# A change to a kernel

A Trainium2 kernel in Tile. Each change is traced through the code before it is run; then its result is given, and at the end why.

## The inputs

From the reference program:

~~~python
D_MODEL = 2048
BATCH = 1
SEQ = 256
DEPTH = 1
GRID_W = 64
CTX_LEN = 256
HEAD_DIM = 128
MIX_WIDTH = D_MODEL
ATT_HEADS = MIX_WIDTH // 2 // HEAD_DIM
KV_HEADS = ATT_HEADS // 4
GROUP = ATT_HEADS // KV_HEADS
M_HEADS = (MIX_WIDTH - ATT_HEADS * HEAD_DIM) // HEAD_DIM
ATT_Q_W = ATT_HEADS * HEAD_DIM
KV_W = KV_HEADS * HEAD_DIM
M_W = M_HEADS * HEAD_DIM
N_GATES = 4 * M_HEADS
PROJ_WIDTH = ATT_Q_W + 2 * KV_W + 4 * M_W + N_GATES
SPLIT_POINTS = (ATT_Q_W, ATT_Q_W + KV_W, ATT_Q_W + 2 * KV_W, ATT_Q_W + 2 * KV_W + 2 * M_W,
                ATT_Q_W + 2 * KV_W + 3 * M_W, ATT_Q_W + 2 * KV_W + 4 * M_W)
AXIS_DIM = HEAD_DIM // 2
ROPE_THETA = 10000.0
Q_BLOCK = 128
MLSTM_CHUNK = 64
CONV_K = 5
D_FF = 256 * ((8 * D_MODEL // 3 + 255) // 256)
N_MOD = 9
RMS_EPS = 1e-6
kernel_name = 'hybrid_gqa_mlstm_macaron_dit_layer'
_drawn_inputs = setup_inputs
def setup_inputs(seed: int = 0) -> dict:
    key = jax.random.key(seed)
    ks = jax.random.split(key, 20)
    D = D_MODEL
    nrm = lambda k, shape, scale: jax.random.normal(k, shape, jnp.float32) * scale
    f_bias = jnp.linspace(3.0, 6.0, M_HEADS, dtype=jnp.float32)
    gate_sel = jnp.array([0.0, 1.0, 0.0, 1.0], jnp.float32)
    gate_b = (nrm(ks[16], (DEPTH, 4, M_HEADS), 0.1)
              + gate_sel[None, :, None] * f_bias[None, None, :]).reshape(DEPTH, N_GATES)
    return {
        'x': nrm(ks[0], (BATCH, SEQ, D), 1.0),
        'c': nrm(ks[1], (BATCH, D), 1.0),
        'ctx': nrm(ks[2], (BATCH, CTX_LEN, D), 1.0),
        'c_ctx': nrm(ks[3], (D,), 1.0),
        'w_mod': nrm(ks[4], (DEPTH, D, N_MOD * D), 0.5 * D ** -0.5),
        'b_mod': nrm(ks[5], (DEPTH, N_MOD * D), 0.02),
        'g_norm': 1.0 + nrm(ks[6], (DEPTH, 3, D), 0.02),
        'w_ffn1_up': nrm(ks[7], (DEPTH, D, 2 * D_FF), D ** -0.5),
        'w_ffn1_down': nrm(ks[8], (DEPTH, D_FF, D), D_FF ** -0.5),
        'w_ffn2_up': nrm(ks[9], (DEPTH, D, 2 * D_FF), D ** -0.5),
        'w_ffn2_down': nrm(ks[10], (DEPTH, D_FF, D), D_FF ** -0.5),
        'w_in': nrm(ks[11], (DEPTH, D, PROJ_WIDTH), D ** -0.5),
        'q_gain': 1.0 + nrm(ks[12], (DEPTH, HEAD_DIM), 0.02),
        'k_gain': 1.0 + nrm(ks[13], (DEPTH, HEAD_DIM), 0.02),
        'conv_w': nrm(ks[14], (DEPTH, CONV_K, 2 * M_W), CONV_K ** -0.5),
        'conv_b': nrm(ks[15], (DEPTH, 2 * M_W), 0.02),
        'gate_b': gate_b,
        'm_gain': 1.0 + nrm(ks[17], (DEPTH, M_W), 0.02),
        'w_out': nrm(ks[18], (DEPTH, MIX_WIDTH, D), MIX_WIDTH ** -0.5),
        'g_final': 1.0 + nrm(ks[19], (D,), 0.02),
    }
def setup_inputs(seed=0):
    import zlib
    import numpy as np
    out = dict(_drawn_inputs(seed))
    spreads = {}
    factors = {'b_mod': 3.204,
     'g_norm': 8.0,
     'q_gain': 8.0,
     'k_gain': 8.0,
     'conv_b': 64.0,
     'm_gain': 64.0,
     'g_final': 8.395,
     'conv_w': 4.446}
    for name, (base, spread) in spreads.items():
        noise = np.random.default_rng([zlib.crc32(name.encode()), seed]).standard_normal(out[name].shape)
        drawn = base * np.exp(spread * noise) if base else spread * noise
        out[name] = __import__('jax').numpy.asarray(drawn.astype(out[name].dtype))
    for name, factor in factors.items():
        out[name] = (out[name] * factor).astype(out[name].dtype)
    return out
~~~

## The kernel

This version passes the check below. Parts that the changes do not touch are left out, as marked.

~~~python
from contextlib import ExitStack
import numpy as np
import concourse.bass as bass
import concourse.tile as tile
from concourse import mybir
from concourse._compat import with_exitstack
F32 = mybir.dt.float32
F32R = mybir.dt.float32r
BF16 = mybir.dt.bfloat16
FP8 = mybir.dt.float8e5
AF = mybir.ActivationFunctionType
ALU = mybir.AluOpType
AX = mybir.AxisListType
PSUM = bass.MemoryType.PSUM
DRAM = bass.MemoryType.DRAM
P = 128
D = 2048
KT = D // P
T = 256
HD = 128
NH = 8
NKV = 2
GRID_W = 64
D_FF = 256 * ((8 * D // 3 + 255) // 256)
NF = D_FF // P
NPRE = 3
# ... lines 27 to 32 stand in the diff
EPS = 1e-6
ISQ = HD ** -0.5
CTX, LAT = 0, 1
PAIRS = (((0, 0), (0, 1), (1, 1)), ((0, 0), (1, 0), (1, 1)))
AQ0, AK0, AV0, MQ0, MK0, MV0, MO0, GT0 = 0, 1024, 1280, 1536, 2560, 3584, 4608, 5632
@with_exitstack
def tile_layer(ctx: ExitStack, tc: tile.TileContext, I: dict, out: bass.AP):
    nc = tc.nc
    pool = lambda **k: tc.tile_pool(**k)
    cst = ctx.enter_context(pool(name="cst", bufs=1))
    wp = ctx.enter_context(pool(name="wp", bufs=2))
# ... lines 44 to 46 left out
    dr = ctx.enter_context(pool(name="dr", bufs=1, space=DRAM))
    edge = ctx.enter_context(pool(name="edge", bufs=1, side="right"))
    edge.tile([P, 56], F32, name="edge")
    def bank():
        return ps["mm"].tile([P, 512], F32, tag="mm", name="mm")
    def tbank():
        return ps["tr"].tile([P, 512], F32, tag="tr", name="tr")
    class Pinned:
        def __init__(self, engine):
            self.engine = engine
        def __getattr__(self, name):
            def issue(*a, **k):
                ins = getattr(self.engine, name)(*a, **k)
                tc.keep_in_program_order(ins)
# ... lines 61 to 68 left out
    def triangle(out, src, d):
        nc.gpsimd.affine_select(out=out, in_=src, pattern=[[d, P]], compare_op=ALU.is_ge, fill=0.0, base=0, channel_multiplier=-d)
    triangle(ident, ones, 1)
    triangle(ident, ident, -1)
    vecs = cst.tile([P, 9 * KT + 3 * KT + 16 * 5 + 16], F32, name="vecs")
    bmT = vecs[:, 0:144].rearrange("p (c k) -> p c k", c=9)
    gnT = vecs[:, 144:192].rearrange("p (c k) -> p c k", c=3)
    cwT = vecs[:, 192:272].rearrange("p (m j) -> p m j", j=5)
    cbT = vecs[:, 272:288]
    def raw_tile(n=2048):
        t = wp.tile([P, 2048], F32, tag="raw", name="raw", bufs=3)
        return t if n == 2048 else t[:, :n]
    def split(raw, n=2048):
        half = n // 2
        parts = []
        for h in range(2):
            hi = wp.tile([P, 1024], F32R, tag="hi", name="hi", bufs=4)[:, :half]
            lo = wp.tile([P, 1024], F32R, tag="lo", name="lo", bufs=4)[:, :half]
            src = raw[:, h * half : (h + 1) * half]
            nc.scalar.activation(hi, src, AF.Copy)
            vector[0].tensor_tensor(lo, src, hi.bitcast(F32), op=ALU.subtract)
            parts.append((hi, lo))
        def at(w):
            h, o = divmod(w.start, half)
            return tuple(x[:, o : o + w.stop - w.start] for x in parts[h])
        return at
    beside = {"load": iter(()), "part": iter(())}
    def load_split(src, n=2048):
        raw = raw_tile(n)
        nc.sync.dma_start(raw, src)
        wt = split(raw, n)
        next(beside["load"], None)
        return wt
    def mm3(out_ap, sh, sl, mh, ml, first, last, skip=False):
        tensor[0].matmul(out_ap, sh, mh, start=first, stop=False, skip_group_check=skip)
        tensor[0].matmul(out_ap, sh, ml, start=False, stop=False, skip_group_check=skip)
        tensor[0].matmul(out_ap, sl, mh, start=False, stop=last, skip_group_check=skip)
# ... lines 106 to 113 left out
    def normalised(x, ss4, act=False):
        s1 = sm.tile([P, 1], F32, tag="s1", name="s1")
        nc.vector.tensor_reduce(s1, ss4, axis=AX.X, op=ALU.add)
        r = rsqrt_mean(s1, D)
        if act:
            nc.scalar.activation(x, x, AF.Copy, scale=r)
        else:
            nc.vector.tensor_scalar(x, x, r, None, op0=ALU.mult)
    def sumsq4(x):
        ss4 = sm.tile([P, 4], F32, tag="ss4", name="ss4", bufs=4)
        for cb in range(NCB):
            sumsq(ss4[:, cb : cb + 1], x[:, cb * CB : (cb + 1) * CB])
        return ss4
    class Conditions:
        def __init__(self, half, load, at):
            self.half, self.load, self.at = half, load, at
    sm.tile([P, 16], F32, name="smpad", bufs=1)
    cc = sm.tile([32, P], F32, tag="gr", name="cc")
    tc.keep_in_program_order(nc.sync.dma_start(cc, I["cc"]))
    nc.scalar.activation(cc, cc, AF.Silu)
# ... lines 134 to 136 left out
    mod_rows = {i: dr.tile([2, D], F32, name=f"mod{i}") for i in (2, 5, 8)}
    mT = cst.tile([P, 9, 2, KT, 2], F32, name="mT")
    ccd = dr.tile([2, D], F32, name="ccd")
    def conditions(cB, h0, h1, seqs=(CTX, LAT)):
        for s in seqs:
            nc.sync.dma_start(cB[s], ccd[s, h0 * 1024 : h1 * 1024].partition_broadcast(P))
    def mod_half(raw, cB, junk, i, seqs, kt, h):
        for s in seqs:
            ins = nc.vector.scalar_tensor_tensor(junk() if junk else raw, raw, 1.0, cB[s], op0=ALU.mult, op1=ALU.mult, accum_out=mT[:, i, s, kt, h : h + 1], **({"saturate": False} if junk else {}))
            tc.keep_in_program_order(ins)
# ... lines 147 to 151 left out
    def mod_items(items, load, raws, n_raws, cB, junk, pace, half=None):
        waits = 0
        done = 0
        late, ahead = [], []
        def step():
            if late and late[0][0] <= done:
                mod_rows_out(*late.pop(0)[1:])
        def fetch(i, kt, h):
            raw = raws()
            load(raw, I["w_mt"][i - 2, kt, :, h * 1024 : (h + 1) * 1024])
            ahead.append(raw)
        for item in items[:n_raws]:
            fetch(*item)
        for n, (i, kt, h) in enumerate(items):
            if cB.half(h) != half:
                half = cB.half(h)
                cB.load(half)
                waits += WAIT
            while done < np.interp(n, *zip((0, 0), *pace)) + waits:
                done += 1
                step()
                yield
            seqs = (CTX, LAT) if i < 5 else (LAT,)
            mod_half(ahead.pop(0), cB.at(h), junk, i, seqs, kt, h)
# ... lines 176 to 180 left out
        while late:
            done += 1
            step()
# ... lines 184 to 186 left out
    def mod_late(sp, i0, i1, pace):
        cB = sp.tile([P, 1024], F32, name="cBl", bufs=1)
        cond = Conditions(lambda h: h, lambda h: conditions({LAT: cB}, h, h + 1, (LAT,)), lambda h: {LAT: cB})
        raws = lambda: sp.tile([P, 1024], F32, tag="sraw", name="sraw", bufs=2)
        return mod_items(half_items(i0, i1), nc.sync.dma_start, raws, 2, cond, None, pace)
    class Beside:
        def __init__(self, sp, i0, i1, early, n_early, pace):
# ... lines 194 to 201 left out
            for x in early:
                self.fetch(x, True, nc.gpsimd)
        def fetch(self, x, early, queue):
            if self.asked >= (self.n_early if early else len(self.items)):
                return
            i, kt, h = self.items[self.asked]
            pin(queue.dma_start(x, I["w_mt"][i - 2, kt, :, h * 1024 : (h + 1) * 1024]))
            self.slots[self.asked] = x, early
            self.asked += 1
        def one(self):
            i, kt, h = self.items[self.n]
            x, early = self.slots[self.n]
            mod_half(x, {LAT: self.cB}, None, i, (LAT,), kt, h)
            self.due.append((self.done + 1, self.n))
            self.n += 1
        def finish(self, n):
            i, kt, h = self.items[n]
            x, early = self.slots.pop(n)
            self.fetch(x, early, nc.sync)
            left[i] -= 1
            if not left[i]:
                self.late += [(self.done + 2, i, s, v) for s, v in mod_end(i, (LAT,))]
        def close_early(self):
            while self.n < self.n_early:
                self.one()
            while self.due:
                self.finish(*self.due.pop(0)[1:])
        def steps(self):
            half = None
            while self.n < len(self.items) or self.due or self.late:
                while self.n < len(self.items):
                    h = self.items[self.n][2]
                    if h != half:
                        half = h
                        conditions({LAT: self.cB}, h, h + 1, (LAT,))
                        self.waits += WAIT
                    if self.done < np.interp(self.n, *zip((0, 0), *self.pace)) + self.waits:
                        break
                    self.one()
                yield
                self.done += 1
                for x in [x for x in self.due if x[0] <= self.done]:
                    self.due.remove(x)
                    self.finish(*x[1:])
                if self.late and self.late[0][0] <= self.done:
                    mod_rows_out(*self.late.pop(0)[1:])
    def pin(ins):
        tc.keep_in_program_order(ins)
    def mod_end(i, seqs):
        n, q = divmod(i, 3)
        cols = []
        for s in seqs:
            dst = (SH, SC)[q][:, n, s, :] if q < 2 else sm.tile([P, KT], F32, tag="gv", name="gv")
            mod_sum(dst, i, s, slice(0, KT))
            if q == 1:
                scale_of(n, s, slice(0, KT))
            elif q == 2:
                cols.append((s, dst))
        return cols
    def mod_rows_out(i, s, v):
        pg = tbank()
        tc.keep_in_program_order(nc.tensor.transpose(pg[:KT, :P], v, ident))
# ... lines 264 to 266 left out
    def gate_bc(gp, i, s, cb, bufs=2):
        g = gp.tile([P, CB], F32, tag="gate", name="gate", bufs=bufs)
        nc.sync.dma_start(g, mod_rows[i][s, cb * CB : (cb + 1) * CB].partition_broadcast(P))
        return g
    scratch = []
    def to_hT(xs, n, s, hhi, hlo, c0, ks=range(KT)):
        for k0 in ks[::2]:
            tb = tbank()
            for kk in range(2):
                for t in range(2):
                    k = k0 + kk
                    tensor[0].transpose(tb[:, kk * 256 + t * P : kk * 256 + (t + 1) * P], xs[t][:, k * P : (k + 1) * P], ident)
            affine_split(tb.rearrange("p (k c) -> p k c", k=2), n, ((k0, s), (k0 + 1, s)), hhi[:, k0 : k0 + 2, c0 : c0 + 256], hlo[:, k0 : k0 + 2, c0 : c0 + 256])
            yield
    def affine_split(src, n, pairs, hh, hl):
        h = scratch[-1].tile([P, 2, 256], F32, tag="h", name="h", bufs=2)
        for kk, (k, s) in enumerate(pairs):
            sc, sh = SC[:, n, s, k : k + 1], SH[:, n, s, k : k + 1]
            nc.scalar.activation(hh[:, kk, :], src[:, kk, :], AF.Identity, scale=sc, bias=sh)
            if kk:
                vector[0].tensor_scalar(h[:, kk, :], src[:, kk, :], sc, sh, op0=ALU.mult, op1=ALU.add)
            else:
                nc.scalar.activation(h[:, kk, :], src[:, kk, :], AF.Identity, scale=sc, bias=sh)
        vector[0].tensor_tensor(hl, h, hh.bitcast(F32), op=ALU.subtract)
    def steps(it, n=1):
        for _ in range(n):
            next(it, None)
    def drain(it):
        for _ in it:
            pass
    def weave(main, side, every=1, skip=0):
        for n, _ in enumerate(main):
            if n >= skip and (n - skip) % every == every - 1:
                next(side, None)
    def products(wup, pre, k0, k1, hhi, hlo, early=False):
        n = (k1 - k0) * P
        most = min(2 * NPRE, 2048 // n // 2 * 2)
        def load(u0):
            nu = min(most, 2 * NPRE - u0)
            raw = raw_tile(n * nu)
            tc.keep_in_program_order(
                nc.sync.dma_start(
                    raw.rearrange("p (u c) -> p u c", u=nu),
                    wup[u0 // 2 : (u0 + nu) // 2, :, :, k0 * P : k1 * P].rearrange("f a p c -> p (f a) c"),
                )
            )
            return raw, nu
        ahead = load(0)
        if early:
            wt = split(ahead[0], n * ahead[1])
        yield
        for u0 in range(0, 2 * NPRE, most):
            raw, nu = ahead
            if u0 or not early:
                wt = split(raw, n * nu)
            if u0 + most < 2 * NPRE:
                ahead = load(u0 + most)
            for u in range(nu):
                b = pre[(u0 + u) // 2][u % 2]
                for k in range(k0, k1):
                    w = slice(u * n + (k - k0) * P, u * n + (k - k0 + 1) * P)
                    mm3(b, *wt(w), hhi[:, k, :], hlo[:, k, :], k == 0, k == KT - 1)
                yield
    xsrc = {CTX: I["ctx"], LAT: I["x"]}
    x1d = dr.tile([T, D], F32, name="x1d")
    x2d = dr.tile([T, D], F32, name="x2d")
    hcm = pool(name="hp", bufs=1, side="right")
    hpool = hcm.__enter__()
# ... lines 335 to 342 stand in the diff
        nc.tensor.transpose(pc[:, :32], cc, ident[:32, :32])
        nc.vector.tensor_copy(cP[:, :, 0:2], pc[:, :32].rearrange("p (s k) -> p k s", s=2))
        xs0 = {}
        vector[0], tensor[0] = Pinned(nc.vector), Pinned(nc.tensor)
        cB = st.tile([P, 2, D], F32, name="cB")
        junk = st.tile([P, 1024], BF16, name="junkv")
        def diagonal(s):
            m = raw_tile()[:32]
            m3 = m.rearrange("p (k c) -> p k c", k=KT)
            vector[0].tensor_tensor(
                m3, cc.unsqueeze(1).to_broadcast([32, KT, P]), ident[:32, s * KT : (s + 1) * KT].unsqueeze(2).to_broadcast([32, KT, P]), op=ALU.mult
            )
            return m
        def spread(s, m):
            for q in range(4):
                b = pre[q // 2][q % 2]
                w = slice(q * CB, (q + 1) * CB)
                tensor[0].matmul(b, ones[:32, :], m[:, w], start=True, stop=True)
                if s:
                    nc.scalar.activation(cB[:, s, w], b, AF.Copy)
                else:
                    vector[0].tensor_copy(cB[:, s, w], b)
        def x_tile(s, t, shared=False):
            x = xs0[s, t]
            ss4 = sm.tile([P, 4], F32, tag="ss4", name="ss4", bufs=4)
            for cb in range(NCB):
                if not (shared and cb % 2):
                    sumsq(ss4[:, cb : cb + 1], x[:, cb * CB : (cb + 1) * CB])
                else:
                    xc = x[:, cb * CB : (cb + 1) * CB]
                    vector[0].scalar_tensor_tensor(junk[:, :CB], xc, 1.0, xc, op0=ALU.mult, op1=ALU.mult, accum_out=ss4[:, cb : cb + 1])
            s1 = sm.tile([P, 1], F32, tag="s1", name="s1")
            vector[0].tensor_reduce(s1, ss4, axis=AX.X, op=ALU.add)
            r = rsqrt_mean(s1, D)
            for c in (slice(0, 256), slice(256, D)):
                vector[0].tensor_scalar(x[:, c], x[:, c], r, None, op0=ALU.mult)
        first_tb = pre[-1][-1]
# ... lines 380 to 404 stand in the diff
        def mod_sums(i, k0, k1, last=iter(())):
            n = (k1 - k0) * P
            nk = 2048 // n
            b = tbank()[:, :n]
            for g in range(KT // nk):
                if g == KT // nk - 1:
                    steps(last)
                raw = mod_unit()
                for j in range(nk):
                    k = nk * g + j
                    q = 32 * (j % 4)
                    tensor[0].matmul(
                        b[q : q + 32, :], cP[:, k, :], raw[:, j * n : (j + 1) * n], start=k < 4, stop=k >= KT - 4, tile_position=(0, q), skip_group_check=True
                    )
                yield
            row = st.tile([P, 256], F32, tag="row", name="row", bufs=3)[:, :n]
            nc.scalar.activation(row, b, AF.Copy)
            turns.append((i, k0, k1, row))
        def biased(i, k0, k1):
            dst = (SH, SC)[i][:, 0, :, k0:k1]
            vector[0].tensor_tensor(dst, dst, bmT[:, i, k0:k1].unsqueeze(1).to_broadcast([P, 2, k1 - k0]), op=ALU.add)
        def mod_turned():
            for i, k0, k1, row in turns:
                p2 = tbank()[:, : (k1 - k0) * P]
                for j in range(k1 - k0):
                    tensor[0].transpose(p2[:, j * P : (j + 1) * P], row[:, j * P : (j + 1) * P], ident)
                vector[0].tensor_reduce(
                    (SH, SC)[i][:, 0, :, k0:k1], p2.rearrange("p (k j x) -> p x k j", j=4, x=32)[:, 0:2], axis=AX.X, op=ALU.add
# ... lines 433 to 449 stand in the diff
                            junk.bitcast(FP8), raw, 1.0, cB[:, s, :], op0=ALU.mult, op1=ALU.mult, accum_out=SH[:, 0, s, k0 : k0 + 1], saturate=False
                        )
                    biased(0, k0, k0 + 1)
            mod_turned()
# ... lines 454 to 459 stand in the diff
                    for s in (CTX, LAT):
                        for t in range(2):
                            x_turned(k0, s, t, tb)
                x_scaled(k0, tb)
            else:
                for s in (CTX, LAT):
                    drain(to_hT([xs0[s, 0], xs0[s, 1]], 0, s, hhi, hlo, 256 * s, range(k0, k1)))
            drain(prods)
            prods = following
            if k1 == KT:
                nc.sync.dma_start(ccd.rearrange("s (k p) -> (s k) p", p=P), cc)
        drain(prods)
        vector[0], tensor[0] = nc.vector, nc.tensor
    hidd = [dr.tile([P, 4, FB, P], F32, name=f"hid{n}") for n in range(NF // FB)]
    NB = NF // FB
# ... lines 475 to 481 left out
    def hid_load(n, raw):
        nc.sync.dma_start(raw, hidd[n].rearrange("p t j c -> p (t j c)"))
    def pinned(ins):
        tc.keep_in_program_order(ins)
    def split_to(dst, src):
        if len(src.shape) == 3:
            dst = dst.rearrange("p a (s c) -> p a s c", s=2)
        pinned(nc.scalar.activation(dst[:, 0], src, AF.Copy))
        pinned(nc.vector.tensor_tensor(dst[:, 1], src, dst[:, 0].bitcast(F32), op=ALU.subtract))
    def quarters(raw):
        v = raw.rearrange("p (s t c) -> p s t c", s=2, t=2)
        return [v[:, :, t, :] for t in range(2)]
    def hid_slot(tag):
        return [x.rearrange("p s k c -> p (s k c)") for x in form(tag, "hid")]
    chcm = pool(name="ch", bufs=1)
    chp = chcm.__enter__()
    chain_ = [chp.tile([P, 2048], F32, name=f"chain{c}") for c in range(2)]
    accum = lambda dst, src: nc.gpsimd.dma_start(dst, src, accum_op=ALU.add)
    with pool(name="f1u", bufs=1) as f1u:
        junk8 = sm.tile([P, 512], BF16, tag="junk", name="junk8", bufs=1).bitcast(FP8)
        cBh = f1u.tile([P, 2, 1024], F32, name="cBh")
        def sraw():
# ... lines 504 to 531 stand in the diff
        quarter = lambda t, kh: [x[:, :, t, 8 * kh : 8 * kh + 8, :] for x in hv]
        a11, a12, a21, a22 = quarter(0, 0), quarter(0, 1), quarter(1, 0), quarter(1, 1)
        s3 = a21
        def token_forms():
            sub = lambda o, x, y: nc.vector.tensor_tensor(o, x, y, op=ALU.subtract)
            neg_sub = lambda o, x, y: nc.vector.scalar_tensor_tensor(o, x, -1.0, y, op0=ALU.mult, op1=ALU.subtract)
            def parts(s, x):
                return x[0][:, s].bitcast(F32), x[1][:, s].bitcast(F32)
            def put(dst, s, v):
                nc.scalar.activation(dst[0][:, s], v, AF.Copy)
                sub(dst[1][:, s], v, dst[0][:, s].bitcast(F32))
# ... lines 543 to 572 left out
        steps(forms, 2)
        turn = []
        def turned():
            if not turn:
                return
            n, t, ca = turn.pop(0)
            tb = tbank()
            for j in range(FB):
                nc.tensor.transpose(tb[:, j * P : (j + 1) * P], ca[:, j * P : (j + 1) * P], ident)
            stg = chp.tile([P, CB], F32, tag="stg", name="stg")
            nc.scalar.activation(stg, tb, AF.Copy, scale=-1.0)
# ... lines 584 to 591 stand in the diff
            def p1(s):
                ca[s] = ca_tile()
                nc.scalar.activation(ca[s], X[s], AF.Copy)
            def c11(s):
                add(ca[s], Z[s], ca[s])
                nc.scalar.activation(ca[s], ca[s], AF.Silu)
            def kept(s):
                cy[s] = f1u.tile([P, CB], F32, tag="cy", name="cy", bufs=2)
                nc.scalar.activation(cy[s], Y[s], AF.Copy)
            def p35(s):
                cb[s] = c12_tile()
                nc.scalar.activation(cb[s], Y[s], AF.Copy)
            def c12(s):
                add(cb[s], X[s], cb[s])
                mul(ca[s], ca[s], cb[s])
                turn.append((n, 2 * s, ca[s]))
            def c22(s):
                add(cy[s], X[s], cy[s])
                ca[s] = ca_tile()
                nc.scalar.activation(ca[s], X[s], AF.Copy)
            def c21(s):
                add(ca[s], Y[s], ca[s])
                nc.scalar.activation(ca[s], ca[s], AF.Silu)
                mul(ca[s], ca[s], cy[s])
                turn.append((n, 2 * s + 1, ca[s]))
            def chained(ab, c):
                return lambda q: accum(chain_[q], part(n, ab, c + q))
            def again(q):
                if n + 1 < NB:
                    first_chain(n + 1, q)
                else:
                    nc.sync.dma_start(chain_[q], I["w_dn1"][0, 2 * q])
            def loaded(q):
                ra[q] = raw_tile()
                nc.sync.dma_start(ra[q], part(n, 1, 2 + q))
                return ra[q]
            def plain(q):
                r = raw_tile()
# ... lines 630 to 632 left out
            order = (
# ... lines 634 to 636 left out
                (s4, loaded, Y, False, lambda q: accum(ra[q], part(n, 1, q)), p35),
                (s2, held, X, False, chained(0, 2), c12),
# ... lines 639 to 641 left out
            for m, (a, src, dst, fresh, then, use) in enumerate(order):
                if fresh:
                    dst.update({s: bank() for s in range(2)})
                for q in range(2):
                    wt = split(src(q))
                    if then:
                        then(q)
                    after(2 * m + q)
                    for s in range(2):
                        for j in range(4):
                            k = 4 * q + j
                            hi, lo = a[0][:, s, k, :], a[1][:, s, k, :]
                            mm3(dst[s], hi, lo, *wt(slice(j * CB, (j + 1) * CB)), fresh and k == 0, k == 7, True)
                        if q and use:
                            use(s)
                        elif not s:
                            turned()
        halves = [cBh[:, q, :] for q in range(2)]
# ... lines 660 to 665 stand in the diff
                cond.load(0)
            if step == 7:
                drain(forms)
            if step > 7:
                steps(side)
        def last_steps(step):
            if step not in (6, 7, 8, 9):
                steps(side)
            if step == 6:
                raws.extend(hid_slot("n"))
            if step in (6, 8):
                hid_load(step // 2 - 3, raws[step // 2 - 3].bitcast(F32))
            if step == 10:
                place0.extend(x.rearrange("p (a c) -> p a c", a=2) for x in hid_slot("s"))
            if step in (11, 12):
                split_to(place0[step - 11], quarters(raws[step - 11].bitcast(F32))[0])
        raws, place0 = [], []
        quad(1, first_steps)
        for n in range(2, NB - 1):
            quad(n, lambda step: steps(side))
# ... lines 686 to 692 left out
    scratch.append(f1)
    acc = f1.tile([P, 4, D], F32, name="acc", bufs=1)
    ss1 = {}
    col = lambda t, cb: acc[:, t, cb * CB : (cb + 1) * CB]
    sums = [hpool.tile([P, 4, 2, 1024], F32R, tag=g, name=f"sums{g}") for g in ("hh", "hl")]
    place = {g: sums[q // 4][:, q % 4] for q, g in enumerate(("a11", "a12", "n1", "s4", "s2", "s3", "a22"))}
    def two(name):
        return f1.tile([P, 2, CB], F32, tag="two", name=name)
# ... lines 701 to 709 left out
    def last_split(h):
        if not hid10:
            hid10.extend(hid_slot("s"))
        w = slice(h * 1024, (h + 1) * 1024)
        pinned(nc.scalar.activation(hid10[0][:, w], raws[0][:, w], AF.Copy))
# ... lines 715 to 735 left out
    def both_gates(cb, seqs=(CTX, LAT)):
        g = two("gate")
        for s in seqs:
            nc.sync.dma_start(g[:, s, :], mod_rows[2][s, cb * CB : (cb + 1) * CB].partition_broadcast(P))
        return g
    LAST = [(CTX, cb) for cb in (1, 3, 0, 2)] + [(LAT, cb) for cb in (2, 0, 3, 1)]
    last_gates = []
    def last_gate(i):
        if i % 4 in (0, 2) and len(last_gates) < 4:
            g = two("gate")
            last_gates.extend((g[:, 0, :], g[:, 1, :]))
        if i < len(LAST):
            s, cb = LAST[i]
            nc.sync.dma_start(last_gates[i % 4], mod_rows[2][s, cb * CB : (cb + 1) * CB].partition_broadcast(P))
    NP = (NB - 1) // 2
    def pair(p):
        X, Y, Z, ra = {}, {}, {}, {}
        gates = None
        w = lambda m, cb: I["w_dn1"][2 * p + m, cb]
        def put(t, cb, b, first=False):
            if first and p == 0:
                nc.scalar.activation(col(t, cb), b, AF.Copy)
            else:
                nc.vector.tensor_tensor(col(t, cb), col(t, cb), b, op=ALU.add)
        def through_gate(t, cb):
# ... lines 761 to 764 left out
            accum(col(t, cb), xsrc[s][tt * P : (tt + 1) * P, cb * CB : (cb + 1) * CB])
# ... lines 766 to 774 left out
        def c12(c, s):
# ... lines 776 to 784 left out
        def loaded(m, cb):
            raw = raw_tile()
            nc.sync.dma_start(raw, w(m, cb))
            return raw
        def again(c):
            if p + 1 < NP:
                nc.sync.dma_start(chain_[c], I["w_dn1"][2 * p + 2, 2 * c])
        def b22(c):
            ra[c] = loaded(1, 2 * c + 1)
            return ra[c]
        held = lambda c: chain_[c]
        GATES = {0: 0, 1: 2, 4: 1, 5: 3, 11: 0, 12: 2}
        ahead, used = [], {}
        order = (
            ("a11", held, X, True, lambda c: accum(chain_[c], w(0, 2 * c + 1)), c11x),
            ("a12", lambda c: loaded(1, 2 * c), Z, True, None, c11z),
            ("n1", held, Y, True, lambda c: accum(chain_[c], w(1, 2 * c + 1)), p5),
            ("s4", b22, Y, False, lambda c: accum(ra[c], w(0, 2 * c + 1)), p35),
            ("s2", held, X, False, lambda c: accum(chain_[c], w(1, 2 * c)), c12),
# ... lines 804 to 807 left out
        for m, (g, src, dst, fresh, then, use) in enumerate(order):
            a = place0[m] if p == 0 and m < 2 else place[g]
            for c in range(2):
                wt = split(src(c))
                if then:
                    then(c)
                for x in todo.get(2 * m + c, "").split():
                    if x.startswith("raw"):
# ... lines 816 to 818 left out
                if p == NP - 1:
                    if (2 * m + c) in GATES:
                        ahead.append(both_gates(GATES[2 * m + c]))
# ... lines 822 to 824 left out
                    if m in (1, 4, 6):
                        gates = used[c] = ahead.pop(0)
                    elif m == 5:
                        gates = used[c]
                for s in range(2):
                    if fresh:
                        dst[c, s] = tbank() if c and dst is not X else bank()
                    for j in range(FB):
                        k = slice((FB * s + j) * P, (FB * s + j + 1) * P)
                        mm3(dst[c, s], a[:, 0, k], a[:, 1, k], *wt(slice(j * CB, (j + 1) * CB)), fresh and j == 0, j == FB - 1, True)
# ... lines 835 to 837 left out
    def block_products(b, wt, t):
        for j in range(FB):
            w = slice((FB * t + j) * P, (FB * t + j + 1) * P)
            mm3(b, hid10[0][:, w], hid10[1][:, w], *wt(slice(j * CB, (j + 1) * CB)), j == 0, j == FB - 1)
    hhi = hpool.tile([P, KT, 512], F32R, tag="hh", name="hhi")
    hlo = hpool.tile([P, KT, 512], F32R, tag="hl", name="hlo")
    def adaln(s):
        for t in range(2):
            x = acc[:, 2 * s + t, :]
            normalised(x, ss1[2 * s + t], s == LAT and t)
        yield
        yield from to_hT([acc[:, 2 * s, :], acc[:, 2 * s + 1, :]], 1, s, hhi, hlo, 256 * s)
    def last1():
        norm = iter(())
        kept = {}
        for s in (CTX, LAT):
            for i, (_, cb) in [(i, x) for i, x in enumerate(LAST) if x[0] == s]:
                n = i % NCB
                c = slice(cb * CB, (cb + 1) * CB)
                wt = kept.pop(cb, None) or load_split(I["w_dn1"][NB - 1, cb])
                if s == CTX and n >= NCB - 2:
                    kept[cb] = wt
                last_gate(i + 2)
                g = last_gates[i % 4]
                for t in range(2 * s, 2 * s + 2):
                    b = bank()
                    block_products(b, wt, t)
                    a = acc[:, t, c]
                    y = chp.tile([P, CB], F32, tag="stg", name="y")
                    half_gated(y, b, g)
                    nc.vector.tensor_tensor(a, a, y, op=ALU.add)
                    if s == LAT:
# ... lines 870 to 873 left out
                    steps(norm, (1, 0, 0, 0, 2, 2, 2, 2)[2 * n + t % 2])
# ... lines 875 to 879 left out
    def products_of(bs, wt, n, ks, toks):
        for j, k in enumerate(ks):
            w = slice(j * n, (j + 1) * n)
            for t in toks:
                tt = slice(t * P, (t + 1) * P)
                mm3(bs[t], hhi[:, k, tt], hlo[:, k, tt], *wt(w), k == 0, k == KT - 1)
            next(beside["part"], None)
            yield
    def project(name, n, toks, bs):
        bs.update({t: bank()[:, :n] for t in toks})
        for g in range(4):
            wt = load_split(I[name][g], 4 * n)
            yield from products_of(bs, wt, n, range(4 * g, 4 * g + 4), toks)
    b_c = {t: bank()[:, :256] for t in range(4)}
    parts = [load_split(I["w_c"][g]) for g in range(2)]
    for s in (CTX, LAT):
        for g, wt in enumerate(parts):
            weave(products_of(b_c, wt, 256, range(8 * g, 8 * g + 8), (2 * s, 2 * s + 1)), norm1, 1, 0 if g else 4)
# ... lines 898 to 900 left out
    with ExitStack() as mx:
# ... lines 902 to 908 left out
        nc.sync.dma_start(gb, I["gate_b"].partition_broadcast(P))
        gt = one([P, 4, 32], "gt")
        v1 = {s: one([P, 2, NH, 130], f"v1{s}", tag="v1l" if s else "slotA") for s in (CTX, LAT)}
        for s in (CTX, LAT):
            nc.gpsimd.memset(v1[s][:, :, :, 128:130], 1.0)
        def ev_mv(h0, c0, bs):
            for t, b in bs.items():
# ... lines 916 to 919 left out
                nc.scalar.activation(v1[s][:, tt, h0 : h0 + nh, 0:HD], b[:, c0:].rearrange("p (h d) -> p h d", d=HD), AF.Copy)
# ... lines 921 to 923 left out
        beside["part"] = mods.steps()
# ... lines 925 to 936 left out
        negMd = dr.tile([NH, 2, T], F32, name="negMd")
        def gates():
# ... lines 939 to 945 left out
            pb = tbank()
# ... lines 947 to 955 left out
            for d in range(2):
                pu = tbank()
# ... lines 958 to 960 left out
                pu = tbank()
# ... lines 962 to 995 left out
            ph = tbank()
# ... lines 997 to 1000 left out
            pm = tbank()
# ... lines 1002 to 1015 left out
        def conv(b, ch, ns):
            y = m1.tile([P, 512], F32, tag="cy", name="cy", bufs=3)[:, : ns * T]
# ... lines 1018 to 1020 left out
            for j in (0, 1, 3, 4):
                o = j - 2
                src = slice(max(o, 0), T + min(o, 0))
# ... lines 1024 to 1042 left out
        def channels(name, h, N, b):
            wt = load_split(I[name][h])
# ... lines 1045 to 1057 left out
        st = states()
# ... lines 1059 to 1144 left out
        rope = m1.tile([P, 2, 2, P], F32, tag="cy", name="rope", bufs=3)
# ... lines 1146 to 1163 left out
            sq = m1.tile([P, 512], F32, tag="cy", name="sq", bufs=3)[:, : nh * HD]
# ... lines 1165 to 1168 left out
            xn = m1.tile([P, 512], F32, tag="cy", name="xn", bufs=3)[:, : nh * HD]
# ... lines 1170 to 1223 left out
        for n, _ in enumerate(project("w_q0", 512, (2, 3), bq[0])):
# ... lines 1225 to 1277 left out
                sq = m1.tile([P, 512], F32, tag="cy", name="msq", bufs=3)
# ... lines 1279 to 1301 left out
        for n, _ in enumerate(project("w_o1", 512, (2, 3), bo[1])):
# ... lines 1303 to 1310 left out
        for n, _ in enumerate(project("w_q1", 512, (2, 3), bq[1])):
# ... lines 1312 to 1346 left out
        def out_proj(cb, gs, bs):
            bs.extend(bank() for _ in range(2))
            for n, g in enumerate(gs):
                wt = load_split(I["w_out"][cb, g])
# ... lines 1351 to 1408 left out
        for cb in range(NCB):
            bs = []
            weave(out_proj(cb, (1,), bs), xT)
            if cb == NCB - 1:
                pre = [[bank()[:, : T + 2], bank()[:, : T + 2]] for _ in range(NPRE)]
                prods = products(I["w_up2"], pre, 0, 4, h2hi, h2lo)
# ... lines 1415 to 1437 left out
        for q in range(NCB):
            if q:
                prods = products(I["w_up2"], pre, 4 * q, 4 * q + 4, h2hi, h2lo)
# ... lines 1441 to 1448 left out
    with f2x:
# ... lines 1450 to 1457 left out
        def tail(pab, f, hids):
            sh = sm.tile([P, 2], F32, tag="den", name="shift", bufs=4)
            for i in range(2):
                nc.vector.tensor_copy(sh[:, i : i + 1], pab[i][:, T : T + 1])
            sa = sab_tile()[:, :T]
            nc.vector.tensor_tensor(sa, pab[0][:, :T], rB, op=ALU.mult)
            nc.scalar.activation(sa, sa, AF.Silu, bias=sh[:, 0:1])
            b = sab_tile()[:, :T]
            nc.vector.tensor_tensor(b, pab[1][:, :T], rB, op=ALU.mult)
            nc.vector.scalar_tensor_tensor(sa, b, sh[:, 1:2], sa, op0=ALU.add, op1=ALU.mult)
            split_hid(hids, f, sa)
# ... lines 1469 to 1471 left out
        for f in range(NPRE, FB):
            pab = []
            for ab in range(2):
                wt = load_split(I["w_up2"][f, ab])
# ... lines 1476 to 1479 left out
            sa = sab_tile()[:, :T]
# ... lines 1481 to 1541 left out
        def turned():
            if not turn:
                return
            n, t, sa, sign = turn[0]
# ... lines 1546 to 1562 left out
        def wait_turn(n, t, sa, sign):
            turn.append((n, t, sa, sign))
            turn.sort(key=lambda x: x[:2])
        def ca_tile():
            return f2b.tile([P, CB], F32, tag="ca", name="ca")
        def quad(n):
# ... lines 1569 to 1583 left out
            def c12():
# ... lines 1585 to 1602 left out
            def loaded(q):
# ... lines 1604 to 1620 left out
            for m, (a, src, dst, fresh, then, use) in enumerate(order):
                for q in range(2):
                    if q == 0 and fresh:
                        B[dst] = psx.tile([P, 512], F32, tag=dst, name=dst)
                    wt = split(src(q))
# ... lines 1626 to 1633 left out
        def up(n):
            sab = []
            for ab in range(2):
                bs = [bank() for _ in range(2)]
                for u in range(4):
                    wt = load_split(part(n, ab, u))
# ... lines 1640 to 1662 left out
        def down(n):
            assert (n, 1) in done or not n
            for cb in range(NCB):
                wt = load_split(I["w_dn2"][n, cb])
# ... lines 1667 to 1690 left out
        def before_final():
            drain(beside["load"])
# ... lines 1693 to 1702 left out
        for u, _ in enumerate(units()):
# ... lines 1704 to 1715 left out
        def last2():
            parts = []
            for cb in range(NCB):
# ... lines 1719 to 1721 left out
                raw = raw_tile()
# ... lines 1723 to 1812 left out
def kernel(**inputs):
# ... lines 1814 to 1817 left out
    I = {k[3:]: nc.dram_tensor(k, v.shape, mybir.dt.from_np(v.dtype), kind="ExternalInput").ap() for k, v in arrays.items()}
# ... lines 1819 to 1823 left out
~~~

## The check

Each version is built for the chip and then run in the instruction-level simulator with its race detector on. The run must end, and the outputs must be finite and agree with the reference within bounds. A version can fail by a data race, a semaphore race, a deadlock, NaN or inf, wrong values, a read of memory that it has not written, or a refusal by the build. The simulator fills memory that was never written with NaN and refuses most reads of bytes that still belong to an earlier tile. Tile gives a tile its slot at its first write; tiles of one tag take their slots in the order in which the code first writes them, while other ready work may be reordered; a deadlock over slots is found when the kernel is built. The race detector takes semaphore waits and drains, with what follows from them, as order. Queue order serves between TensorE's matmuls and transposes, except in the row-tile case below; on another engine it does not order a compute instruction's write after an earlier compute instruction's read, whatever the distance. It also counts as data races, when nothing orders them, two engines on one PSUM bank and 32-partition quadrant, reads included; two matmuls from different row tiles of one tiling mode into one bank and quadrant; and two Pool instructions in which different Q7 cores both read or both write the same 16 partitions, the cores being counted from each operand's start partition. A wait on an engine's compute instruction covers its earlier compute instructions. Most reads of SBUF or PSUM bytes last written under another tensor's name are refused, padding included.

## Change 1, to the kernel above

~~~diff
--- before.py
+++ after.py
@@ -27,6 +27,18 @@
 WAIT = 3
 PACE2 = 70 / 73
 BLOCKS = ((0, 1), (1, 2)) + tuple((k, k + 2) for k in range(2, 16, 2))
+def _column_plan():
+    out = []
+    for k0, k1 in BLOCKS:
+        fs = (0, 1, 2) if k1 <= 4 else (1, 2, 3) if k1 <= 10 else (2, 3, 0)
+        groups = [[(f, k0, k1) for f in fs]]
+        if k1 == KT:
+            groups.append([(1, 10, 16)])
+        out.append(groups)
+    return out
+COLUMN_PLAN = _column_plan()
+PUT_BY = {(0, 4): 3, (1, 10): 0}
+LATER = {6: (3, 0, 4), 12: (0, 4, 10)}
 FB = 4
 CB = 512
 NCB = D // CB
@@ -335,8 +347,50 @@
     hhi = hpool.tile([P, KT, 512], F32R, tag="hh", name="hhi")
     hlo = hpool.tile([P, KT, 512], F32R, tag="hl", name="hlo")
     pre = [[bank(), bank()] for _ in range(NPRE)]
+    slot = dict(enumerate(pre))
+    put_by = {f: [dr.tile([P, CB], F32, name=f"by{f}{ab}") for ab in range(2)] for f in (0, 1)}
     with pool(name="st", bufs=1) as st:
         scratch.append(st)
+        begun = set()
+        def columns(groups, early=False):
+            def load(g):
+                n = sum(2 * (k1 - k0) * P for _, k0, k1 in g)
+                raw = raw_tile(n)
+                o = 0
+                for f, k0, k1 in g:
+                    w = 2 * (k1 - k0) * P
+                    pin(nc.sync.dma_start(raw[:, o : o + w].rearrange("p (a c) -> p a c", a=2), I["w_up1"][f, :, :, k0 * P : k1 * P].rearrange("a p c -> p a c")))
+                    o += w
+                return raw, n
+            ahead = load(groups[0])
+            if early:
+                wt = split(*ahead)
+            yield
+            for i, g in enumerate(groups):
+                if i or not early:
+                    wt = split(*ahead)
+                if i + 1 < len(groups):
+                    ahead = load(groups[i + 1])
+                o = 0
+                for f, k0, k1 in g:
+                    if f not in slot:
+                        slot[f] = [tbank(), tbank()]
+                    for ab in range(2):
+                        for k in range(k0, k1):
+                            new = (f, ab) not in begun
+                            begun.add((f, ab))
+                            mm3(slot[f][ab], *wt(slice(o, o + P)), hhi[:, k, :], hlo[:, k, :], new, k == KT - 1 or (f, k + 1) in PUT_BY)
+                            o += P
+                            if k % 2 or k1 - k0 == 1:
+                                yield
+                    if (f, k1) in PUT_BY:
+                        for ab in range(2):
+                            t = st.tile([P, CB], F32, tag="by", name="by", bufs=1)
+                            nc.scalar.activation(t, slot[f][ab], AF.Copy)
+                            nc.sync.dma_start(put_by[f][ab], t)
+                            begun.discard((f, ab))
+                        del slot[f]
+                        slot[PUT_BY[f, k1]] = [bank(), bank()]
         cP = st.tile([P, KT, 32], F32, name="cP")
         nc.gpsimd.memset(cP, 0.0)
         pc = tbank()
@@ -380,25 +434,15 @@
         def x_turned(k, s, t, tb=first_tb):
             o = s * 256 + t * P
             tensor[0].transpose(tb[:, o : o + P], xs0[s, t][:, k * P : (k + 1) * P], ident)
-        for s in (CTX, LAT):
-            for t in range(2):
-                x = xs0[s, t] = st.tile([P, D], F32, name=f"xs{s}{t}")
-                tc.keep_in_program_order(nc.sync.dma_start(x, xsrc[s][t * P : (t + 1) * P, :]))
-        tc.keep_in_program_order(nc.sync.dma_start(vecs, I["vecs"]))
-        diagonals = [diagonal(s) for s in (CTX, LAT)]
-        spread(CTX, diagonals[0])
-        x_tile(CTX, 0)
-        x_turned(0, CTX, 0)
-        spread(LAT, diagonals[1])
-        for s, t in ((CTX, 1), (LAT, 0), (LAT, 1)):
-            x_tile(s, t, s == LAT and t == 1)
-            x_turned(0, s, t)
         def x_scaled(k, tb):
             w = lambda x: x[:, k, :].rearrange("p (s c) -> p s c", s=2)
             affine_split(tb.rearrange("p (s c) -> p s c", s=2), 0, ((k, CTX), (k, LAT)), w(hhi), w(hlo))
         prods = iter(())
         unit = iter(range(32))
+        loaded = []
         def mod_unit():
+            if loaded:
+                return loaded.pop(0)
             raw = st.tile([P, 2048], F32, tag="mraw", name="mraw", bufs=4)
             tc.keep_in_program_order(nc.sync.dma_start(raw, I["w_m0"][next(unit)]))
             return raw
@@ -433,17 +477,34 @@
                 )
                 biased(i, k0, k1)
             turns.clear()
-        turns = []
-        for k0, k1 in BLOCKS:
+        turns, back = [], iter(())
+        loaded.extend([mod_unit() for _ in range(2)])
+        pin(nc.sync.dma_start(vecs, I["vecs"]))
+        for s in (CTX, LAT):
+            for t in range(2):
+                x = xs0[s, t] = st.tile([P, D], F32, name=f"xs{s}{t}")
+                pin(nc.sync.dma_start(x, xsrc[s][t * P : (t + 1) * P, :]))
+        diagonals = [diagonal(s) for s in (CTX, LAT)]
+        def tokens():
+            spread(CTX, diagonals[0])
+            x_tile(CTX, 0)
+            x_turned(0, CTX, 0)
+            spread(LAT, diagonals[1])
+            for s, t in ((CTX, 1), (LAT, 0), (LAT, 1)):
+                x_tile(s, t, s == LAT and t == 1)
+                x_turned(0, s, t)
+        for (k0, k1), groups in zip(BLOCKS, COLUMN_PLAN):
             kk = slice(k0, k1)
-            following = products(I["w_up1"], pre, k0, k1, hhi, hlo, k0 == 0)
+            following = columns(groups, k0 == 0)
+            if k0 in LATER:
+                back = columns([[LATER[k0]]])
+                steps(back)
             if k1 - k0 == 2:
                 raw = mod_unit()
             for i in range(2):
                 for _ in mod_sums(i, k0 if i else k1 - 1, k1, following if i else iter(())):
                     steps(prods, 3 - (k1 - k0))
-                if k0 == 0:
-                    mod_turned()
+                    steps(back)
                 if not i and k1 - k0 == 2:
                     for s in (CTX, LAT):
                         vector[0].scalar_tensor_tensor(
@@ -454,6 +515,8 @@
             steps(prods)
             for s in (CTX, LAT):
                 scale_of(0, s, kk)
+            if not k0:
+                tokens()
             if k1 - k0 == 1:
                 tb = tbank() if k0 else first_tb
                 if k0:
@@ -504,28 +567,32 @@
             return f1u.tile([P, 1024], F32, tag="sraw", name="sraw", bufs=2)
         def ca_tile():
             return f1u.tile([P, CB], F32, tag="ca", name="ca", bufs=2)
-        def tail(f, pab):
-            sa = ca_tile()
-            nc.scalar.activation(sa, pab[0], AF.Silu)
-            nc.vector.tensor_tensor(sa, sa, pab[1], op=ALU.mult)
+        def tail(f, first=None):
+            a, b = slot[f]
+            if first:
+                for x, y in zip(first, (a, b)):
+                    nc.vector.tensor_tensor(x, y, x, op=ALU.add)
+                a, b = first
+            sa = a if first else ca_tile()
+            nc.scalar.activation(sa, a, AF.Silu)
+            nc.vector.tensor_tensor(sa, sa, b, op=ALU.mult)
             nc.sync.dma_start(hidd[0][:, :, f, :], sa.rearrange("p (t c) -> p t c", t=4))
+        def firsts(f):
+            out = [c12_tile() if f else f1u.tile([P, CB], F32, tag="cy", name="cy", bufs=2) for _ in range(2)]
+            for x, src in zip(out, put_by[f]):
+                nc.sync.dma_start(x, src)
+            return out
         def part(n, ab, c):
             return I["w_up1b"][n - 1, ab, c]
         def first_chain(n, c):
             nc.sync.dma_start(chain_[c], part(n, 0, c))
         for c in range(2):
             first_chain(1, c)
-        for f in range(NPRE):
-            tail(f, pre[f])
-        for f in range(NPRE, FB):
-            pab = []
-            for ab in range(2):
-                wt = load_split(I["w_up1"][f, ab])
-                b = bank()
-                for k in range(KT):
-                    mm3(b, *wt(slice(k * P, (k + 1) * P)), hhi[:, k, :], hlo[:, k, :], k == 0, k == KT - 1)
-                pab.append(b)
-            tail(f, pab)
+        def c12_tile():
+            return f1u.tile([P, CB], F32, tag="c12", name="c12", bufs=2)
+        first_of = {f: firsts(f) for f in (0, 1)}
+        tail(2)
+        tail(3)
         n1, s2, s4 = form("n", "n1"), form("s", "s2"), form("t", "s4")
         view = lambda x: x.rearrange("p k (s t c) -> p s t k c", s=2, t=2)
         hv = [view(x) for x in (hhi, hlo)]
@@ -584,8 +651,6 @@
             nc.sync.dma_start(hidd[n][:, t].rearrange("p j c -> p (j c)"), stg)
         add = lambda o, x, y: nc.vector.tensor_tensor(o, x, y, op=ALU.add)
         mul = lambda o, x, y: nc.vector.tensor_tensor(o, x, y, op=ALU.mult)
-        def c12_tile():
-            return f1u.tile([P, CB], F32, tag="c12", name="c12", bufs=2)
         def quad(n, after=lambda step: None):
             X, Y, Z = {}, {}, {}
             ca, cy, cb, ra = {}, {}, {}, {}
@@ -660,6 +725,8 @@
         cond = Conditions(lambda h: h, lambda h: conditions(halves, h, h + 1), lambda h: halves)
         side = mod_items(half_items(2, 5), nc.sync.dma_start, sraw, 2, cond, lambda: junk8, ((96, (NB - 2) * 14 - 2),), 0)
         def first_steps(step):
+            if step in (0, 6):
+                tail(step // 6, first_of[step // 6])
             if step in (1, 2, 3, 4, 5, 6):
                 steps(forms)
             if step == 5:
~~~

### Trace

1. The hunks, in order.
 - Plan: `_column_plan`, `PUT_BY`, `LATER`, over the nine `BLOCKS`.
 - st head: `slot`, four DRAM tiles `put_by`, the generator `columns`, and a new tag `by` ([P,512] F32, bufs=1) in `st`. It uses tags `raw`, `hi`, `lo`, `mm`, `tr`.
 - Token block: the x loads, `spread` and `x_tile` move out of line; `loaded` is added to `mod_unit`.
 - Loop: two `w_m0` units are prefetched; `tokens()` runs in block 0; `columns` replaces `products`; `back` is stepped; the inner `mod_turned()` calls go.
 - f1u: `tail(f, first)`, `firsts`, borrowed tags `cy` and `c12`; the separate f=3 products go.
 - `c12_tile` moves earlier; `first_steps` gains `tail` at steps 0 and 6.

2. Is every (f, k) product taken once? `fs` is (0,1,2) for blocks ending at 1, 2, 4; (1,2,3) for 6, 8, 10; (2,3,0) for 12, 14, 16, plus the group (1,10,16). So f=2 has 0..15. f=3 has 4..15 and `LATER[6]` = (3,0,4). f=0 has 0..3, then 10..15 and `LATER[12]` = (0,4,10). f=1 has 0..9 and 10..15. All four are complete.

3. Does `back` finish before the stop matmul? `mod_sums` for i=0 has n=128, nk=16: one yield. For i=1, n=256, nk=8: two yields. So `steps(back)` runs three times a block, after the initial load step. (3,0,4) yields after k=1 and k=3 for each ab, four in all; blocks 6 and 8 give six steps. (0,4,10) yields at 5, 7, 9 for each ab, six in all; blocks 12 and 14 give exactly six, and the sixth emits k=8,9 of ab=1. The k=15 matmul of f=0 sits in the columns of block 14, drained after the loop. No product is lost and the stop comes last.

4. Start flags. `begun` is per (f, ab). f=0 begins at k=0, stops at k=3 because (0,4) is in `PUT_BY`, and `begun.discard` makes its next matmul start again. f=1 likewise stops at k=9 and starts at 10. For f=3 the first matmul may come from block 4's columns or from `back`; either sets start once. Each accumulation has its own bank, so one `first_mm` cannot clear another group's bits, which the Trainium skill's PSUM page warns of for a shared bank and quadrant.

5. Does `slot` exist when read? In iteration 4, `drain(prods)` completes block 2's columns: f=0 is copied, deleted, and `slot[3] = [bank(), bank()]`. `slot[3]` is first used in iteration 6. `slot[0]` returns when block 8's columns drain in iteration 10, and is first used in iteration 12. `slot[1]` is absent at (1,10,16), so it takes two `tbank()` tiles. No KeyError.

6. PSUM space. Six `mm` tiles are live in `pre`. Each put-by ends a pair's readers with `nc.scalar.activation(t, slot[f][ab], AF.Copy)` before the replacement pair is first written, so six suffice. The bufs counts stand in left-out lines; two `tr` tiles are already needed at once by the plain code's paired use of `tbank`. Does `slot[1]` holding both `tr` tiles block a later `tbank`? It lives until `tail(1, ...)` at step 6. In quad 1 `turned()` returns while `turn` is empty, and `turn` is filled first by `c12`, whose entry follows `s4`. `s4` calls `p35`, which fills `cb` for `c12`, and the same sequence in `pair` puts `s4` at m=3 and `s2` at m=4: step 9. `steps(side)` begins above step 7. The left-out form lines are unseen. On printed lines no `tbank` write precedes step 6.

7. `mm` tiles in f1u. `tail(2)` and `tail(3)` come before quad 1. X's two `bank()` calls precede `after(0)`, but a slot is taken at first write, and `tail(0)` is emitted by `after(2 * m + q)` before the first `mm3`. Four tiles are free anyway by then.

8. `firsts(0)` takes both `cy` tiles and `firsts(1)` both `c12` tiles. `tail(0)` at step 0 ends the `cy` pair; `kept` needs a loaded Y, so it comes later than the first entry. `tail(1)` is emitted at step 6, and `p35` runs with `if q and use`, at step 7. The new users come after the releases.

9. Legality of `tail`. `tensor_tensor(x, y, x)` has one PSUM input, y, and one SBUF input; the plain form `tensor_tensor(sa, sa, b)` with PSUM b is also one. With `first`, a and b become SBUF tiles. The adds give k 0..3 plus 4..15 for f=0 and 0..9 plus 10..15 for f=1. The `put_by` tiles are written whole under the names that `firsts` reads, and Tile puts the DMA write before the DMA read.

10. `split` and `at`. Widths are 768, 1536, 1024 and 1536; halves 384, 768, 512 and 768 are all multiples of 128, so no `slice(o, o + P)` crosses a half. The loads fill every column of the width, in (f, a, k) order, which is the order in which `o` advances.

11. Deadlock over `hi`/`lo` (4 each): `prods` holds two, `back` two across two blocks. The next block's split takes the two that the drained `prods` gave up. For iterations 6, 8, 10 a ring works as well: pairs 0, 1 for block 4, 2, 3 for `back`, 0, 1 for block 6, then 2, 3 after `back` has ended. `raw` (3): the diagonals take two and block 0's load the third; the next load waits for `spread`, already emitted earlier. In iteration 6 the tiles of block 4 and `back` are split before the following load. The last block's second load waits only for earlier splits. `by` has one slot: the second copy waits for the first DMA, which waits for nothing later.

12. Does moving `tokens()` break a bank? `spread` writes `pre[0]` and `pre[1]`, and `x_turned` writes `first_tb = pre[-1][-1]`. Block 0's columns, stepped once by `last`, only load and split; their matmuls begin in iteration 1, after `x_scaled(0, first_tb)`. The banks are then overwritten with start=True. `cB` is first read in a block of width 2, after `spread`.

13. Removal of the inner `mod_turned()`: for block 0 both rows now stay in `turns` until the call after the loop, two of `row`'s three slots. `scale_of` still follows it. `mod_unit` pops units 0 and 1 in their old order; `vecs` is loaded before `biased` reads it.

14. Space while `st` is open. `st`: 2048 + 16384 + 2048 + 32768 + 32768 + 3072 + 4096 = 93184, plus `by` 2048 = 95232. Printed `wp` 57344, `hpool` 65536: 218112 bytes. The version before had 216064, already above 208 KiB (212992), so the usable limit here is larger, at most 229376. Constants add about 5 KiB; the `sm` pool is partly left out, so the total cannot be formed. The 2 KiB growth remains a possible refusal.

15. Weighing. Coverage, start flags, slots and tags close. The riskiest access is `slot[1]` on both `tr` tiles, closed by `tail(step // 6, first_of[step // 6])` at step 6, before `turn` is filled. Space is the one open matter. The version is expected to pass.

Verdict before the run: it passes the check (chance of passing: 77 in 100).

### Result

The version passed the check. It also gave the right result on a Trainium2 chip.

## Why change 1 passed

A near version deadlocked:

~~~text
DeadlockException: Deadlock detected!
Tile ca_1777 (needed by I-1778, InstTensorTensor from kernel.py::577) is waiting for a slot of tag 'ca' (without tag= or offset=, a tile's tag is its name) of pool 'f1u' (bufs=2); all of that tag's slots are held by ca_1584, ca_1598.
Tile c12_1836 (needed by I-1837, InstActivation from kernel.py::671) is waiting for a slot of tag 'c12' (without tag= or offset=, a tile's tag is its name) of pool 'f1u' (bufs=2); all of that tag's slots are held by c12_1488, c12_1489.
[cut]
~~~

From that version to this one (the hunks that bear on the fault; 6 others are left out):

~~~diff
--- before.py
+++ after.py
@@ -572,10 +569,10 @@
             return f1u.tile([P, CB], F32, tag="ca", name="ca", bufs=2)
         def tail(f, first=None):
-            sa, b = ca_tile(), slot[f][1]
-            a = slot[f][0]
+            a, b = slot[f]
             if first:
-                nc.vector.tensor_tensor(sa, a, first[0], op=ALU.add)
-                nc.vector.tensor_tensor(first[1], b, first[1], op=ALU.add)
-                a, b = sa, first[1]
+                for x, y in zip(first, (a, b)):
+                    nc.vector.tensor_tensor(x, y, x, op=ALU.add)
+                a, b = first
+            sa = a if first else ca_tile()
             nc.scalar.activation(sa, a, AF.Silu)
             nc.vector.tensor_tensor(sa, sa, b, op=ALU.mult)
~~~

The easiest place to break is the pair of deferred calls `tail(step // 6, first_of[step // 6])` inside quad 1, because the quad's own tiles share tags with them.

By step 6 the `ca` slots (`bufs=2`) hold the two copies that `p1` makes. They stay until `c12` (step 9) and its successors have used them. `c12` reads `cb`, which `p35` writes at step 7 into a `c12` slot. Both `c12` slots hold `firsts(1)` until `tail(1)` has read them. So `tail(1)` must need no `ca` slot. `sa = a if first else ca_tile()`, with `a, b = first`, guarantees this: the result is written in place over the borrowed tile.

The near version had `sa, b = ca_tile(), slot[f][1]`, and `sa` was first written by `nc.vector.tensor_tensor(sa, a, first[0], op=ALU.add)`. Its message shows both halves: `ca_1777`, needed by an InstTensorTensor, finds `ca_1584` and `ca_1598` in place; `c12_1836`, needed by an InstActivation, finds `c12_1488` and `c12_1489`. Those pairs are likely `p1`'s copies and `firsts(1)`. Each side waits for the other.

The deciding rule, from the message, is that a tile waits until a slot of its tag is free. The other edits of that diff were not run separately.

The trace in hindsight. The forecast was right. Step 8 came nearest: it has `firsts(1)` released by `tail(1)` at step 6, before `p35` at step 7. It never asked whether `tail(1)` itself needs a slot, and no step names the tag `ca`; step 15 called `slot[1]` on the `tr` tiles the riskiest access, while the near run broke on `ca` and `c12`. Recounted, the back steps (four and six), the split widths and the 218112 bytes hold. The pass settles the open space doubt of step 14 and the unseen counts and form lines of step 6. Those two steps rested on left-out lines.

To carry over. When deferred work is placed inside a loop that shares its tags, list every slot it takes as well as every slot it frees, and check that whatever holds the slot it takes does not itself wait for the slot it frees.
